# A change to a kernel

A Trainium2 kernel in Tile for eight cores. Each change is traced through the code before it is run; then its result is given, and at the end why.

## The inputs

From the reference program:

~~~python
D_MODEL = 1024
BATCH = 1
SEQ = 512
DEPTH = 1
N_META = 16
FOURIER_GROUPS = 4
FOURIER_GROUP_DIM = 128
FOURIER_WIDTH = FOURIER_GROUPS * FOURIER_GROUP_DIM
CONV_HEADS = 8
CONV_HEAD_DIM = 64
CONV_WIDTH = CONV_HEADS * CONV_HEAD_DIM
CONV_TAPS = 3
N_BRANCHES = 2
D_FF = 2816
RMS_EPS = 1e-6
IN_COLS = FOURIER_WIDTH + 3 * CONV_WIDTH + N_BRANCHES * D_MODEL
DILATED_PATTERNS = ((128, 1), (512, 4), (2048, 16))
N_GROUPS = len(DILATED_PATTERNS)
HEADS_PER_GROUP = 4
N_HEADS_A = N_GROUPS * HEADS_PER_GROUP
HEAD_DIM = 128
QKV_WIDTH = N_HEADS_A * HEAD_DIM
ATTN_OUT = HEADS_PER_GROUP * HEAD_DIM
CONV_DIM = D_MODEL
CONV_WIDTH_2 = 31
FFN_CONV_WIDTH = 3
N_BUCKETS = 32
MAX_DISTANCE = 2048
IN_WIDTH = 3 * QKV_WIDTH + 2 * CONV_DIM + 2 * D_MODEL
LN_EPS = 1e-5
NEG_INF = -1e30
_drawn_inputs = setup_float32
def setup_float32(seed=0):
    out = dict(first_inputs(seed))
    for name, value in second_inputs(seed + 1).items():
        if name != "x":
            out[name + "_2"] = value
    return out
def setup_float32(seed=0):
    import zlib
    import numpy as np
    out = dict(_drawn_inputs(seed))
    spreads = {}
    factors = {'b_gates': 8.0,
     'conv_b_mix': 7.19,
     'g_mix_post': 3.018,
     'g_ffn_pre': 2.872,
     'conv_b_ffn': 5.981,
     'g_ffn_post': 14.79,
     'b_gate_2': 38.48,
     'conv_ln_b_2': 55.926,
     'ffn_conv_b_2': 23.197,
     'rel_bias_2': 3.258,
     'conv_dw_b_2': 31.187,
     'conv_ln_g_2': 23.206,
     'norm_mix_pre_2': 4.672,
     'norm_mix_post_2': 17.342,
     'norm_ffn_pre_2': 4.257,
     'norm_ffn_post_2': 19.8}
    for name, (base, spread) in spreads.items():
        noise = np.random.default_rng([zlib.crc32(name.encode()), seed]).standard_normal(out[name].shape)
        drawn = base * np.exp(spread * noise) if base else spread * noise
        out[name] = __import__('jax').numpy.asarray(drawn.astype(out[name].dtype))
    for name, factor in factors.items():
        out[name] = (out[name] * factor).astype(out[name].dtype)
    return out
def setup_inputs():
    return {k: jnp.asarray(v).astype(jnp.bfloat16) for k, v in setup_float32(0).items()}
~~~

## The kernel

This version passes the check below.

~~~python
import numpy as np
import ml_dtypes
import concourse.bass as bass
from concourse import mybir
BF = mybir.dt.bfloat16
F32 = mybir.dt.float32
ALU = mybir.AluOpType
ACTF = mybir.ActivationFunctionType
AX = mybir.AxisListType
ET = mybir.EngineType
D = 1024
L1 = 528
NEG = -1e30
GROUP = [list(range(8))]
def input_shard_spec():
    return {
        "w_down": (None, ("core_a", "core_b", "hbm"), None),
        "w_down_2": (None, ("core_a", "core_b", "hbm"), None),
    }
def _bf(a):
    return np.ascontiguousarray(np.asarray(a, np.float32)).astype(ml_dtypes.bfloat16)
def _dft_tables():
    c = np.arange(128)
    ang = 2 * np.pi * ((c[:, None] * c[None, :]) % 128) / 128
    feat = np.concatenate([np.cos(ang), np.sin(ang)], 1) / np.sqrt(128.0)
    t = np.arange(L1)
    seq = np.zeros((2, L1, 2, 264))
    for hf in range(2):
        tp = (15 + 64 * np.arange(8)[:, None] + 33 * hf + np.arange(33)[None, :]).reshape(-1)
        a = 2 * np.pi * ((t[:, None] * tp[None, :]) % L1) / L1
        seq[hf, :, 0] = np.cos(a) / np.sqrt(L1)
        seq[hf, :, 1] = -np.sin(a) / np.sqrt(L1)
    return _bf(feat), _bf(seq.reshape(2 * L1, 528))
def _bucket(dist):
    d = np.maximum(dist, 1).astype(np.float32)
    large = 16 + (np.log(d / np.float32(16)) / np.float32(np.log(2048 / 16)) * np.float32(16)).astype(np.int32)
    large = np.minimum(large, 31)
    return np.where(dist < 16, dist, large)
def _bias_tables():
    dist = 543 - np.arange(800)
    valid = dist >= 0
    b = _bucket(np.maximum(dist, 0))
    onehot = np.zeros((32, 800))
    onehot[b[valid], np.arange(800)[valid]] = 1.0
    mask = np.full((3, 800), NEG)
    mask[0][valid & (dist <= 128)] = 0.0
    mask[1][valid & (dist % 4 == 0)] = 0.0
    mask[2][valid & (dist % 16 == 0)] = 0.0
    return _bf(onehot), _bf(mask)
def kernel(tc, ins, outs):
    nc = tc.nc
    out = outs[0]
    pid = nc.partition_id()
    hf = pid % 2
    g4 = pid // 2
    feat_np, seq_np = _dft_tables()
    onehot_np, mask_np = _bias_tables()
    feat_d = nc.inline_tensor(feat_np, name="feat_tab")
    seq_d = nc.inline_tensor(seq_np, name="seq_tab")
    onehot_d = nc.inline_tensor(onehot_np, name="onehot_tab")
    bmask_d = nc.inline_tensor(mask_np, name="bmask_tab")
    ident_d = nc.inline_tensor(_bf(np.concatenate([np.eye(128), np.eye(128)[::-1]], 1)), name="ident_tab")
    bvec_d = nc.dram_tensor("bvec_scratch", [3, 768], BF)
    sb = tc.sbuf_pool(name="sb", bufs=1)
    psp = tc.psum_pool(name="ps", bufs=8)
    with sb as P, psp as PS:
        def T(shape, dt, name, tag=None):
            return P.tile(shape, dt, name=name, tag=tag or name)
        def bank(dt=F32):
            return PS.tile([128, 512 if dt == F32 else 1024], dt, name="bank", tag="bank")
        mm = nc.tensor.matmul
        V = nc.vector
        A = nc.scalar
        G = nc.gpsimd
        def bc(ap, shape):
            return ap.to_broadcast(shape)
        idf = T([128, 256], BF, "ident")
        ident = idf[:, 0:128]
        flip = idf[:, 128:256]
        ones = T([128, 128], BF, "ones")
        eps6 = T([128, 1], F32, "eps6")
        eps5 = T([128, 1], F32, "eps5")
        V.memset(ones[:], 1.0)
        V.memset(eps6[:], 1e-6)
        V.memset(eps5[:], 1e-5)
        xt = T([128, 5, D], BF, "xt", "xt")
        x2 = ins["x"][0]
        for i in range(4):
            (nc.sync if i % 2 == 0 else nc.scalar).dma_start(out=xt[:, i, :], in_=x2[128 * i:128 * i + 128, :])
        nc.sync.dma_start(out=xt[0:16, 4, :], in_=ins["meta_tokens"][:, :])
        nc.scalar.dma_start(out=idf[:], in_=ident_d[:, :])
        v0 = T([14, 128], BF, "v0")
        def vrow(dst, row, src, n):
            G.dma_start(out=dst[row:row + n, :], in_=src)
        def r8(name):
            return ins[name][0].rearrange("(k p) -> k p", p=128)
        vrow(v0, 0, r8("g_mix_pre"), 8)
        def wcols(t, src, off, n):
            nc.sync.dma_start(
                out=t, in_=src[:, bass.ds(off, n)].rearrange("(k p) n -> p k n", p=128)
            )
        w1 = ins["w_in"][0]
        w1s = {}
        w1t = T([128, 6, 8, 128], BF, "w1t", "w1t")
        for nm, off in (("u", g4 * 128), ("c", g4 * 128 + 512), ("v", g4 * 128 + 1536), ("b", g4 * 128 + 1024),
                        ("g0", pid * 128 + 2048), ("g1", pid * 128 + 3072)):
            w1s[nm] = w1t[:, len(w1s)]
            wcols(w1s[nm], w1, off, 128)
        for i in range(2):
            vrow(v0, 8 + i, ins["b_gates"][:, bass.ds(pid * 128 + 1024 * i, 128)], 1)
        vrow(v0, 10, ins["conv_w_mix"][0][:, bass.ds(g4 * 128, 128)], 3)
        vrow(v0, 13, ins["conv_b_mix"][:, bass.ds(g4 * 128, 128)], 1)
        feat = T([128, 256], BF, "feat")
        nc.scalar.dma_start(out=feat[:], in_=feat_d[:, :])
        seq = T([128, 5, 2, 264], BF, "seq")
        nc.sync.dma_start(
            out=seq[:, 0:4], in_=seq_d[bass.ds(hf * L1, 512), :].rearrange("(i p) (a t) -> p i a t", p=128, a=2)
        )
        nc.sync.dma_start(
            out=seq[0:16, 4], in_=seq_d[bass.ds(hf * L1 + 512, 16), :].rearrange("p (a t) -> p a t", a=2)
        )
        xo = T([66, D], BF, "xo")
        V.memset(xo[64:66, :], 0.0)
        nc.sync.dma_start(out=xo[0:1, :], in_=ins["meta_tokens"][15:16, :])
        nc.sync.dma_start(out=xo[1:65, :], in_=x2[bass.ds(pid * 64, 64), :])
        def wfull(src, kt, name, tag):
            t = T([128, kt, D], BF, name, tag)
            nc.sync.dma_start(out=t[:], in_=src.rearrange("(k p) n -> p k n", p=128))
            return t
        def wup_load(src, name):
            t = T([128, 8, 2, 352], BF, name, "wup")
            for a in range(2):
                nc.sync.dma_start(
                    out=t[:, :, a, :],
                    in_=src[:, bass.ds(pid * 352 + 2816 * a, 352)].rearrange("(k p) n -> p k n", p=128),
                )
            return t
        def wdown_load(src, name):
            t = T([128, 3, D], BF, name, "wdown")
            nc.sync.dma_start(out=t[:, 0:2, :], in_=src[0:256, :].rearrange("(k p) n -> p k n", p=128))
            nc.sync.dma_start(out=t[0:96, 2, :], in_=src[256:352, :])
            return t
        wf = wfull(ins["w_fourier"][0], 4, "wf", "w4a")
        wc = wfull(ins["w_conv_out"][0], 4, "wc", "w4b")
        wo1 = wfull(ins["w_out"][0], 8, "wo1", "w8")
        wup1 = wup_load(ins["w_up"][0], "wup1")
        wdn1 = wdown_load(ins["w_down"][0], "wdn1")
        v1 = T([106, 128], BF, "v1")
        gnames = ["g_mix_post", "g_ffn_pre", "g_ffn_post", "norm_mix_pre_2", "norm_mix_post_2", "norm_ffn_pre_2",
                  "norm_ffn_post_2", "conv_ln_g_2", "conv_ln_b_2"]
        for i, nm in enumerate(gnames):
            vrow(v1, 8 * i, r8(nm), 8)
        vrow(v1, 72, ins["conv_dw_w_2"][0][:, bass.ds(pid * 128, 128)], 31)
        vrow(v1, 103, ins["conv_dw_b_2"][:, bass.ds(pid * 128, 128)], 1)
        for i in range(2):
            vrow(v1, 104 + i, ins["b_gate_2"][:, bass.ds(pid * 128 + 1024 * i, 128)], 1)
        v2 = T([16, 352], BF, "v2")
        for b, (wn, bn) in enumerate((("conv_w_ffn", "conv_b_ffn"), ("ffn_conv_w_2", "ffn_conv_b_2"))):
            for a in range(2):
                G.dma_start(out=v2[8 * b + 4 * a:8 * b + 4 * a + 3, :], in_=ins[wn][0][:, bass.ds(pid * 352 + 2816 * a, 352)])
                G.dma_start(out=v2[8 * b + 4 * a + 3:8 * b + 4 * a + 4, :], in_=ins[bn][:, bass.ds(pid * 352 + 2816 * a, 352)])
        relb = T([32, 12], BF, "relb")
        G.dma_start(out=relb[:], in_=ins["rel_bias_2"][:, :])
        onehot = T([32, 768], BF, "onehot")
        G.dma_start(out=onehot[:], in_=onehot_d[:, bass.ds(32 - hf * 32, 768)])
        bmask = T([3, 768], BF, "bmask")
        G.dma_start(out=bmask[:], in_=bmask_d[:, bass.ds(32 - hf * 32, 768)])
        w2 = ins["w_in_2"][0]
        w2q = None
        w2k = T([128, 8, 3, 128], BF, "w2k")
        w2v = T([128, 8, 3, 128], BF, "w2v")
        w2r = {nm: T([128, 8, 128], BF, "w2" + nm) for nm in ("cv", "cg", "ga", "gc")}
        for nm, off in (("cv", 4608), ("cg", 5632)):
            wcols(w2r[nm][:], w2, pid * 128 + off, 128)
        for t, base in ((w2k, 1536), (w2v, 3072),):
            for g in range(3):
                wcols(t[:, :, g, :], w2, g4 * 128 + (base + 512 * g), 128)
        for nm, off in (("ga", 6656), ("gc", 7680)):
            wcols(w2r[nm][:], w2, pid * 128 + off, 128)
        wpw = wfull(ins["conv_pw_w_2"][0], 8, "wpw", "w8b")
        def a2a(dst, src, pattern):
            with tc.collective(replica_groups=GROUP, shared_outs=[dst], sems=1) as cc:
                inc = cc.remote_dma_broadcast_einops(dst, src, remote_sem=cc.sems[0], rearrange=pattern)
                cc.wait_inc(cc.sems[0], inc, acquire=[dst])
        def agather(dst, src, pattern):
            with tc.collective(replica_groups=GROUP, shared_outs=[dst], sems=1) as cc:
                inc = cc.remote_dma_broadcast_einops(dst, src, remote_sem=cc.sems[0], repeat=pattern)
                cc.wait_inc(cc.sems[0], inc, acquire=[dst])
        ss = T([128, 5], F32, "ss")
        V.memset(ss[:], 1024.0)
        junk = T([128, D], BF, "junk", "fT")
        for i in range(5):
            n = 128 if i < 4 else 16
            A.activation(junk[:n, :], xt[:n, i, :], ACTF.Square, accum_out=ss[:n, i:i + 1])
        std0 = T([128, 5], F32, "std0")
        A.activation(std0[:], ss[:], ACTF.Sqrt, bias=eps6[:], scale=1.0 / D)
        rst0 = T([128, 5], F32, "rst0")
        V.reciprocal(rst0[:], std0[:])
        xn = xt
        for i in range(5):
            n = 128 if i < 4 else 16
            V.tensor_scalar(xn[:n, i, :], xt[:n, i, :], rst0[:n, i:i + 1], None, ALU.mult)
        def transpose_vec(src, rows, cols, name):
            ps = bank(BF)
            nc.tensor.transpose(ps[:cols, :rows], src, ident[:rows, :rows])
            t = T([128, rows], F32, name)
            V.tensor_copy(t[:cols, :], ps[:cols, :rows])
            return t
        c0 = transpose_vec(v0[:], 14, 128, "c0")
        hT = T([128, 8, 530], BF, "hT", "big_e")
        V.memset(hT[:, :, 528:530], 0.0)
        for dt in range(8):
            ps = bank(BF)
            for i in (4, 0, 1, 2, 3):
                n = 128 if i < 4 else 16
                col = 0 if i == 4 else 16 + 128 * i
                nc.tensor.transpose(ps[:, col:col + n], xn[:n, i, 128 * dt:128 * dt + 128], ident[:n, :n])
            if dt % 2 == 0:
                A.activation(hT[:, dt, 0:528], ps[:, 0:528], ACTF.Copy, scale=c0[:, dt:dt + 1])
            else:
                V.tensor_scalar(hT[:, dt, 0:528], ps[:, 0:528], c0[:, dt:dt + 1], None, ALU.mult)
        def win(base, steps):
            return bass.AP(base.tensor, base.offset, [list(base.ap[0])] + [list(s) for s in steps])
        hTw = T([128, 8, 8, 35], BF, "hTw")
        for k in range(8):
            V.tensor_copy(hTw[:, k], win(hT[:, k, bass.ds(hf * 33 + 14, 483)], [(64, 8), (1, 35)]))
        uT = T([128, L1], BF, "uT", "ubuf0")
        for h in range(2):
            ps = bank()
            for k in range(8):
                mm(ps[:, :264], w1s["u"][:, k, :], hT[:, k, 264 * h:264 * h + 264], start=k == 0, stop=k == 7)
            A.activation(uT[:, 264 * h:264 * h + 264], ps[:, :264], ACTF.Copy)
        pq = T([128, 5, 256], BF, "pq", "kT")
        for i0 in (0, 2, 4):
            ps = bank()
            for i in range(i0, min(i0 + 2, 5)):
                n = 128 if i < 4 else 16
                mm(ps[:n, 256 * (i - i0):256 * (i - i0) + 256], uT[:, 128 * i:128 * i + n], feat[:], start=True, stop=True)
            if i0 < 4:
                V.tensor_copy(pq[:, i0:i0 + 2, :], ps[:, :].rearrange("p (a b) -> p a b", a=2))
            else:
                V.tensor_copy(pq[:16, 4, :], ps[:16, :256])
        s1 = T([128, 8, 198], BF, "s1")
        hg1 = {}
        def cvb(nm, a, n):
            ps = bank()
            w = n * 8
            for k in range(8):
                mm(ps[:, :w], w1s[nm][:, k, :], hTw[:, k, :, a:a + n], start=k == 0, stop=k == 7)
            return ps[:, :w].rearrange("p (s f) -> p s f", s=8)
        pc = cvb("c", 0, 35)
        csb = T([128, 8, 35], F32, "csb", "uacc0")
        A.activation(csb[:], pc, ACTF.Copy)
        pv = cvb("v", 0, 35)
        cv = T([128, 8, 35], F32, "cv", "uacc2")
        V.tensor_tensor(cv[:], csb[:], pv, ALU.mult)
        acc = T([128, 8, 33], F32, "acc1", "uacc1")
        V.tensor_scalar(acc[:], cv[:, :, 0:33], c0[:, 10:11], c0[:, 13:14], ALU.mult, ALU.add)
        V.scalar_tensor_tensor(acc[:], cv[:, :, 1:34], c0[:, 11:12], acc[:], ALU.mult, ALU.add)
        V.scalar_tensor_tensor(acc[:], cv[:, :, 2:35], c0[:, 12:13], acc[:], ALU.mult, ALU.add)
        pb = cvb("b", 1, 33)
        V.tensor_tensor(s1[:, :, 33:66], acc[:], pb, ALU.mult)
        psy = bank()
        for i in range(5):
            n = 128 if i < 4 else 16
            for a in range(2):
                mm(psy[:, :264], pq[:n, i, 128 * a:128 * a + 128], seq[:n, i, a, :], start=(i == 0 and a == 0), stop=(i == 4 and a == 1))
        V.tensor_copy(s1[:, :, 0:33], psy[:, :264].rearrange("p (s f) -> p s f", s=8))
        for gi in range(2):
            for h in range(2):
                ps = bank()
                for k in range(8):
                    mm(ps[:, :264], w1s["g%d" % gi][:, k, :], win(hT[:, k, 15 + 256 * h:15 + 256 * h + 258], [(64, 4), (1, 66)]),
                       start=k == 0, stop=k == 7)
                A.activation(s1[:, 4 * h:4 * h + 4, 66 + 66 * gi:132 + 66 * gi], ps[:, :264].rearrange("p (s f) -> p s f", s=4),
                             ACTF.Sigmoid, bias=c0[:, 8 + gi:9 + gi])
        e1 = T([128, 8, 198], BF, "e1")
        a2a(e1[:], s1[:], "R p S f -> S p R f")
        c1 = transpose_vec(v1[:], 106, 128, "c1")
        def gv(name):
            i = gnames.index(name)
            return c1[:, 8 * i:8 * i + 8]
        c2 = T([128, 3, 16], F32, "c2")
        for i, n in enumerate((128, 128, 96)):
            ps = bank(BF)
            nc.tensor.transpose(ps[:n, :16], v2[:, 128 * i:128 * i + n], ident[:16, :16])
            V.tensor_copy(c2[:n, i, :], ps[:n, :16])
        res = T([128, 8, 66], F32, "res", "resA")
        for q in range(2):
            ps = bank(BF)
            for d4 in range(4):
                dt = 4 * q + d4
                nc.tensor.transpose(ps[:, 66 * d4:66 * d4 + 66], xo[:, 128 * dt:128 * dt + 128], ident[:66, :66])
            V.tensor_copy(res[:, 4 * q:4 * q + 4, :], ps[:, :264].rearrange("p (a b) -> p a b", a=4))
        def stat(sq, n, eps, name):
            ps = bank()
            for k in range(8):
                mm(ps[:, :n], ones[:], sq[:, k, :], start=k == 0, stop=k == 7)
            st = T([128, n], F32, name + "s", "std%d" % n)
            A.activation(st[:], ps[:, :n], ACTF.Sqrt, bias=eps[:], scale=1.0 / D)
            rs = T([128, n], F32, name + "r", "rstd%d" % n)
            V.reciprocal(rs[:], st[:])
            return rs
        def post_norm_add(halves, n, gpost, res_in, name, res_off=0):
            sq = T([128, 8, n], BF, name + "sq", "sq")
            t1 = T([128, 8, n], F32, name + "t1", "tC")
            for h in range(2):
                A.activation(sq[:, 4 * h:4 * h + 4, :], halves[h], ACTF.Square)
                V.tensor_tensor(t1[:, 4 * h:4 * h + 4, :], halves[h], bc(gpost[:, 4 * h:4 * h + 4].unsqueeze(2), [128, 4, n]), ALU.mult)
            rs = stat(sq, n, eps6, name)
            V.tensor_tensor(t1[:], t1[:], bc(rs[:].unsqueeze(1), [128, 8, n]), ALU.mult)
            new = T([128, 8, n], F32, name + "res", {"n1": "resB", "n3": "resA", "n5": "resB", "n7": "resA"}[name])
            V.tensor_tensor(new[:], t1[:], res_in, ALU.add)
            return new
        def pre_norm(r, n, gpre, dst, name):
            sq = T([128, 8, n], BF, name + "sq", "sq")
            A.activation(sq[:], r[:], ACTF.Square)
            hg = T([128, 8, n], F32, name + "hg", "tD")
            G.tensor_tensor(hg[:], r[:], bc(gpre.unsqueeze(2), [128, 8, n]), ALU.mult)
            rs = stat(sq, n, eps6, name)
            V.tensor_tensor(dst, hg[:], bc(rs[:].unsqueeze(1), [128, 8, n]), ALU.mult)
        def tok_mm(w, kts, rhs, n):
            halves = []
            for h in range(2):
                ps = bank()
                for d4 in range(4):
                    dt = 4 * h + d4
                    for k in range(kts):
                        mm(ps[:, n * d4:n * d4 + n], w[:, k, 128 * dt:128 * dt + 128], rhs(k), start=k == 0, stop=k == kts - 1)
                halves.append(ps[:, :4 * n].rearrange("p (a b) -> p a b", a=4))
            return halves
        ya = tok_mm(wf, 4, lambda k: e1[:, 2 * k:2 * k + 2, 0:33], 66)
        yb = tok_mm(wc, 4, lambda k: e1[:, 2 * k:2 * k + 2, 33:66], 66)
        mg1 = T([128, 8, 66], BF, "mg1", "mg")
        ma = T([128, 8, 66], F32, "ma1", "tA")
        mb = T([128, 8, 66], F32, "mb1", "tB")
        for h in range(2):
            sl = slice(4 * h, 4 * h + 4)
            V.tensor_tensor(ma[:, sl, :], e1[:, sl, 66:132], ya[h], ALU.mult)
            V.tensor_tensor(mb[:, sl, :], e1[:, sl, 132:198], yb[h], ALU.mult)
            V.tensor_tensor(mg1[:, sl, :], ma[:, sl, :], mb[:, sl, :], ALU.add)
        mx = tok_mm(wo1, 8, lambda k: mg1[:, k, :], 66)
        r1 = post_norm_add(mx, 66, gv("g_mix_post"), res[:], "n1")
        h2 = T([128, 8, 66], BF, "h2", "hs")
        pre_norm(r1, 66, gv("g_ffn_pre"), h2[:], "n2")
        e2 = T([128, 8, 8, 66], BF, "e2", "big_e")
        agather(e2[:].rearrange("p r k f -> p r (k f)"), h2[:].rearrange("p k f -> p (k f)"), "R p f -> S p R f")
        def ffn(wup, wdn, rhs, n, evac, blk, name):
            fT = T([128, 3, 512], BF, name + "f", "fT")
            msz = (128, 128, 96)
            for i in range(3):
                m = msz[i]
                accs = []
                for a in range(2):
                    buf = T([128, 514], BF, name + "buf%d%d" % (i, a), "ubuf%d" % (2 * (i % 2) + a))
                    for h in range(2):
                        ps = bank()
                        for k in range(8):
                            mm(ps[:m, :4 * n], wup[:, k, a, 128 * i:128 * i + m], rhs(k, h), start=k == 0, stop=k == 7)
                        evac(buf, ps, m, h)
                    cc = c2[:, i, 8 * blk + 4 * a:8 * blk + 4 * a + 4]
                    ac = T([128, 512], F32, name + "acc%d%d" % (i, a), "uacc%d" % (2 * (i % 2) + a))
                    G.tensor_scalar(ac[:m, :], buf[:m, 0:512], cc[:m, 0:1], cc[:m, 3:4], ALU.mult, ALU.add)
                    V.scalar_tensor_tensor(ac[:m, :], buf[:m, 1:513], cc[:m, 1:2], ac[:m, :], ALU.mult, ALU.add)
                    V.scalar_tensor_tensor(ac[:m, :], buf[:m, 2:514], cc[:m, 2:3], ac[:m, :], ALU.mult, ALU.add)
                    accs.append(ac)
                ge = T([128, 512], BF, name + "ge%d" % i, "ge%d" % (i % 2))
                A.activation(ge[:m, :], accs[0][:m, :], ACTF.Gelu_apprx_tanh)
                V.tensor_tensor(fT[:m, i, :], ge[:m, :], accs[1][:m, :], ALU.mult)
            sd = T([128, 8, 8, 64], BF, name + "sd", "xt")
            for dt in range(8):
                ps = bank()
                for i in range(3):
                    m = msz[i]
                    mm(ps[:, :], wdn[:m, i, 128 * dt:128 * dt + 128], fT[:m, i, :], start=i == 0, stop=i == 2)
                src = ps[:, :].rearrange("p (s f) -> p s f", s=8)
                if dt % 2 == 0:
                    A.activation(sd[:, :, dt, :], src, ACTF.Copy)
                else:
                    V.tensor_copy(sd[:, :, dt, :], src)
            rd = T([128, 8, 8, 64], BF, name + "rd", "big_r")
            a2a(rd[:].rearrange("p r k f -> p r (k f)"), sd[:].rearrange("p s k f -> p s (k f)"), "R p S f -> S p R f")
            halves = []
            for h in range(2):
                ps = bank()
                for r in range(8):
                    mm(ps[:, :256], ident[:], rd[:, r, 4 * h:4 * h + 4, :].rearrange("p k f -> p (k f)"), start=r == 0, stop=r == 7)
                halves.append(ps[:, :256].rearrange("p (a b) -> p a b", a=4))
            return halves
        def evac1(buf, ps, m, h):
            v = ps[:m, :264].rearrange("p (s f) -> p s f", s=4)
            A.activation(buf[:m, 1 + 256 * h:257 + 256 * h].rearrange("p (s f) -> p s f", s=4), v[:, :, 1:65], ACTF.Copy)
            if h == 0:
                V.tensor_copy(buf[:m, 0:1], v[:, 0, 0:1])
            else:
                V.memset(buf[:m, 513:514], 0.0)
        def evac2(buf, ps, m, h):
            A.activation(buf[:m, 2 + 256 * h:258 + 256 * h], ps[:m, :256], ACTF.Copy)
            if h == 0:
                V.memset(buf[:m, 0:2], 0.0)
        f1 = ffn(wup1, wdn1, lambda k, h: e2[:, 4 * h:4 * h + 4, k, :], 66, evac1, 0, "f1")
        r2 = post_norm_add(f1, 64, gv("g_ffn_post"), r1[:, :, 1:65], "n3")
        h3 = T([128, 8, 64], BF, "h3", "hs")
        pre_norm(r2, 64, gv("norm_mix_pre_2"), h3[:], "n4")
        e4 = T([128, 8, 8, 64], BF, "e4", "big_e")
        agather(e4[:].rearrange("p r k f -> p r (k f)"), h3[:].rearrange("p k f -> p (k f)"), "R p f -> S p R f")
        wat = wfull(ins["w_attn_out_2"][0], 4, "wat", "w4a")
        w2q = T([128, 8, 3, 128], BF, "w2q", "w4b")
        for g in range(3):
            wcols(w2q[:, :, g, :], w2, g4 * 128 + 512 * g, 128)
        wo2 = wfull(ins["w_out_2"][0], 8, "wo2", "w8")
        wup2 = wup_load(ins["w_up_2"][0], "wup2")
        wdn2 = wdown_load(ins["w_down_2"][0], "wdn2")
        bv = T([3, 768], BF, "bv")
        for h in range(2):
            ps = bank()
            rel3 = win(relb[:, bass.ds(g4, 9)], [(4, 3)])
            mm(ps[:3, :384], rel3, onehot[:, 384 * h:384 * h + 384], start=True, stop=True)
            V.tensor_tensor(bv[:, 384 * h:384 * h + 384], ps[:3, :384], bmask[:, 384 * h:384 * h + 384], ALU.add)
        nc.sync.dma_start(out=bvec_d[:, :], in_=bv[:])
        KR = {(0, 0): (0, 256), (0, 1): (0, 256), (0, 2): (0, 256), (1, 0): (128, 384), (1, 1): (0, 512), (1, 2): (0, 512)}
        btab = {}
        for (t, g), (k0, kn) in KR.items():
            bt = T([128, kn], BF, "bt%d%d" % (t, g))
            o = 288 - 256 * t + k0
            base = bvec_d[g:g + 1, o:o + 1]
            nc.sync.dma_start(out=bt[:], in_=bass.AP(base.tensor, base.offset, [[64, 4], [1, 32], [1, kn]]))
            btab[t, g] = bt
        diag = T([128, 31, 128], BF, "diag", "w1t")
        for k in range(31):
            G.tensor_scalar(diag[:, k, :], ident[:], c1[:, 72 + k:73 + k], 0.0, ALU.mult, ALU.add)
        def proj(w, rhs, n=512):
            ps = bank()
            for k in range(8):
                mm(ps[:, :n], w(k), rhs(k), start=k == 0, stop=k == 7)
            return ps
        full = lambda k: e4[:, :, k, :]
        s5 = T([128, 8, 224], BF, "s5", "s1")
        pg = proj(lambda k: w2r["cg"][:, k, :], full)
        sg = T([128, 512], F32, "sg", "uacc0")
        A.activation(sg[:], pg[:, :], ACTF.Sigmoid)
        pvv = proj(lambda k: w2r["cv"][:, k, :], full)
        cb = T([128, 542], BF, "cb")
        V.memset(cb[:, 0:30], 0.0)
        V.tensor_tensor(cb[:, 30:542], sg[:], pvv[:, :], ALU.mult)
        for i, nm in enumerate(("ga", "gc")):
            ps = proj(lambda k: w2r[nm][:, k, :], full)
            A.activation(s5[:, :, 96 + 64 * i:160 + 64 * i], ps[:, :].rearrange("p (s f) -> p s f", s=8), ACTF.Sigmoid,
                         bias=c1[:, 104 + i:105 + i])
        hq = T([128, 8, 8, 32], BF, "hq", "hTw")
        V.tensor_copy(hq[:].rearrange("p s k f -> p (s k) f"), e4[:].rearrange("p s k f -> p (s k) f")[:, :, bass.ds(hf * 32, 32)])
        h3T = T([128, 8, 8, 64], BF, "h3T", "big_r")
        for k2 in range(2):
            V.tensor_copy(h3T[:, 4 * k2:4 * k2 + 4].rearrange("p k r f -> p r k f"), e4[:, :, 4 * k2:4 * k2 + 4, :])
        kT = T([128, 3, 512], BF, "kT")
        qT = T([128, 3, 256], BF, "qT")
        vt = T([128, 4, 384], BF, "vt")
        for g in range(3):
            ps = proj(lambda k: w2k[:, k, g, :], full)
            A.activation(kT[:, g, :], ps[:, :], ACTF.Copy)
            ps = proj(lambda k: w2q[:, k, g, :], lambda k: hq[:, :, k, :], 256)
            V.tensor_scalar(qT[:, g, :], ps[:, :256], float(128 ** -0.5), None, ALU.mult)
        for i in range(4):
            ps = bank()
            for k in range(8):
                mm(ps[:, :384], h3T[:, k, 2 * i:2 * i + 2, :].rearrange("p r f -> p (r f)"), w2v[:, k].rearrange("p g n -> p (g n)"), start=k == 0, stop=k == 7)
            V.tensor_copy(vt[:, i, :], ps[:, :384])
        ptt = T([128, 2, 11, 128], BF, "ptt", "seq")
        for t in range(2):
            banks = []
            mxs = T([128, 3], F32, "mxs%d" % t)
            for g in range(3):
                k0, kn = KR[t, g]
                ps = bank()
                mm(ps[:, :kn], flip[:], btab[t, g][:], start=True, stop=False)
                mm(ps[:, :kn], qT[:, g, 128 * t:128 * t + 128], kT[:, g, k0:k0 + kn], start=False, stop=True)
                V.reduce_max(mxs[:, g:g + 1], ps[:, :kn], AX.X)
                banks.append(ps)
            ngm = T([128, 1], F32, "ngm%d" % t)
            V.tensor_reduce(ngm[:], mxs[:], AX.X, ALU.max, negate=True)
            sums = T([128, 3], F32, "sums%d" % t)
            tiles = []
            pt = ptt[:, t]
            for g in range(3):
                k0, kn = KR[t, g]
                pr = T([128, 512], BF, "pr%d%d" % (t, g), "pr%d" % g)
                A.activation(pr[:, :kn], banks[g][:, :kn], ACTF.Exp, bias=ngm[:], accum_out=sums[:, g:g + 1])
                pst = bank(BF)
                nk = kn // 128
                for b in range(nk):
                    nc.tensor.transpose(pst[:, 128 * b:128 * b + 128], pr[:, 128 * b:128 * b + 128], ident[:])
                V.tensor_copy(pt[:, len(tiles):len(tiles) + nk, :], pst[:, :kn].rearrange("p (a b) -> p a b", a=nk))
                for b in range(nk):
                    tiles.append((g, k0 // 128 + b))
            den = T([128, 1], F32, "den%d" % t)
            V.reduce_sum(den[:], sums[:], AX.X)
            rden = T([128, 1], F32, "rden%d" % t)
            V.reciprocal(rden[:], den[:])
            po = bank()
            for i, (g, kb) in enumerate(tiles):
                mm(po[:, :128], pt[:, i, :], vt[:, kb, 128 * g:128 * g + 128], start=i == 0, stop=i == len(tiles) - 1)
            ob = T([128, 128], BF, "ob%d" % t)
            V.tensor_scalar(ob[:], po[:, :128], rden[:], None, ALU.mult)
            pot = bank(BF)
            nc.tensor.transpose(pot[:, :128], ob[:], ident[:])
            V.tensor_copy(s5[:, 4 * t:4 * t + 4, 0:32], pot[:, :128].rearrange("p (s f) -> p s f", s=4))
        psc = bank()
        for k in range(31):
            mm(psc[:, :], diag[:, k, :], cb[:, k:k + 512], start=k == 0, stop=k == 30)
        A.activation(s5[:, :, 32:96], psc[:, :].rearrange("p (s f) -> p s f", s=8), ACTF.Identity, bias=c1[:, 103:104])
        e5 = T([128, 8, 224], BF, "e5", "e1")
        a2a(e5[:], s5[:], "R p S f -> S p R f")
        craw = e5[:, :, 32:96]
        psm = bank()
        for k in range(8):
            mm(psm[:, :64], ones[:], craw[:, k, :], start=k == 0, stop=k == 7)
        mean = T([128, 64], F32, "mean")
        A.activation(mean[:], psm[:, :64], ACTF.Copy, scale=1.0 / D)
        xc = T([128, 8, 64], F32, "xc", "tA")
        V.tensor_tensor(xc[:], craw, bc(mean[:].unsqueeze(1), [128, 8, 64]), ALU.subtract)
        sqc = T([128, 8, 64], BF, "sqc", "sq")
        A.activation(sqc[:], xc[:], ACTF.Square)
        xg = T([128, 8, 64], F32, "xg", "tB")
        G.tensor_tensor(xg[:], xc[:], bc(gv("conv_ln_g_2").unsqueeze(2), [128, 8, 64]), ALU.mult)
        rsc = stat(sqc, 64, eps5, "ln")
        V.tensor_tensor(xg[:], xg[:], bc(rsc[:].unsqueeze(1), [128, 8, 64]), ALU.mult)
        V.tensor_tensor(xg[:], xg[:], bc(gv("conv_ln_b_2").unsqueeze(2), [128, 8, 64]), ALU.add)
        cs = T([128, 8, 64], BF, "cs")
        A.activation(cs[:], xg[:], ACTF.Silu)
        ya2 = tok_mm(wat, 4, lambda k: e5[:, 2 * k:2 * k + 2, 0:32], 64)
        yc2 = tok_mm(wpw, 8, lambda k: cs[:, k, :], 64)
        mg2 = T([128, 8, 64], BF, "mg2", "mg")
        ma2 = T([128, 8, 64], F32, "ma2", "tA")
        mb2 = T([128, 8, 64], F32, "mb2", "tB")
        for h in range(2):
            sl = slice(4 * h, 4 * h + 4)
            V.tensor_tensor(ma2[:, sl, :], e5[:, sl, 96:160], ya2[h], ALU.mult)
            V.tensor_tensor(mb2[:, sl, :], e5[:, sl, 160:224], yc2[h], ALU.mult)
            V.tensor_tensor(mg2[:, sl, :], ma2[:, sl, :], mb2[:, sl, :], ALU.add)
        mx2 = tok_mm(wo2, 8, lambda k: mg2[:, k, :], 64)
        r3 = post_norm_add(mx2, 64, gv("norm_mix_post_2"), r2[:], "n5")
        h4 = T([128, 8, 64], BF, "h4", "hs")
        pre_norm(r3, 64, gv("norm_ffn_pre_2"), h4[:], "n6")
        e6 = T([128, 8, 8, 64], BF, "e6", "big_e")
        agather(e6[:].rearrange("p r k f -> p r (k f)"), h4[:].rearrange("p k f -> p (k f)"), "R p f -> S p R f")
        f2 = ffn(wup2, wdn2, lambda k, h: e6[:, 4 * h:4 * h + 4, k, :], 64, evac2, 1, "f2")
        r4 = post_norm_add(f2, 64, gv("norm_ffn_post_2"), r3[:], "n7")
        rb = T([128, 8, 64], BF, "rb")
        A.activation(rb[:], r4[:], ACTF.Copy)
        ps = bank(BF)
        for dt in range(8):
            nc.tensor.transpose(ps[:64, 128 * dt:128 * dt + 128], rb[:, dt, :], ident[:])
        fin = T([64, D], BF, "fin", "xo")
        V.tensor_copy(fin[:], ps[:64, :])
        ef = T([64, 8, D], BF, "ef", "w8")
        agather(ef[:], fin[:], "R p f -> S p R f")
        nc.sync.dma_start(out=out[0].rearrange("(r p) f -> p r f", p=64), in_=ef[:])
~~~

## The check

Each version is built for the chip and then run in the instruction-level simulator with its race detector on. The run must end, and the outputs must be finite and agree with the reference within bounds. A version can fail by a data race, a semaphore race, a deadlock, NaN or inf, wrong values, a read of memory that it has not written, or a refusal by the build. The simulator fills memory that was never written with NaN and refuses most reads of bytes that still belong to an earlier tile. Tile gives a tile its slot at its first write; tiles of one tag take their slots in the order in which the code first writes them, while other ready work may be reordered; a deadlock over slots is found when the kernel is built. The race detector takes semaphore waits and drains, with what follows from them, as order. Queue order serves between TensorE's matmuls and transposes, except in the row-tile case below; on another engine it does not order a compute instruction's write after an earlier compute instruction's read, whatever the distance. It also counts as data races, when nothing orders them, two engines on one PSUM bank and 32-partition quadrant, reads included; two matmuls from different row tiles of one tiling mode into one bank and quadrant; and two Pool instructions in which different Q7 cores both read or both write the same 16 partitions, the cores being counted from each operand's start partition. A wait on an engine's compute instruction covers its earlier compute instructions. Most reads of SBUF or PSUM bytes last written under another tensor's name are refused, padding included.

## Change 1, to the kernel above

~~~diff
--- before.py
+++ after.py
@@ -4,6 +4,7 @@
 from concourse import mybir
 BF = mybir.dt.bfloat16
 F32 = mybir.dt.float32
+HF = mybir.dt.float16
 ALU = mybir.AluOpType
 ACTF = mybir.ActivationFunctionType
 AX = mybir.AxisListType
@@ -30,7 +31,7 @@
         a = 2 * np.pi * ((t[:, None] * tp[None, :]) % L1) / L1
         seq[hf, :, 0] = np.cos(a) / np.sqrt(L1)
         seq[hf, :, 1] = -np.sin(a) / np.sqrt(L1)
-    return _bf(feat), _bf(seq.reshape(2 * L1, 528))
+    return feat.astype(np.float16), seq.reshape(2 * L1, 528).astype(np.float16)
 def _bucket(dist):
     d = np.maximum(dist, 1).astype(np.float32)
     large = 16 + (np.log(d / np.float32(16)) / np.float32(np.log(2048 / 16)) * np.float32(16)).astype(np.int32)
@@ -76,11 +77,10 @@
             return ap.to_broadcast(shape)
         idf = T([128, 256], BF, "ident")
         ident = idf[:, 0:128]
+        identh = T([128, 128], HF, "identh")
         flip = idf[:, 128:256]
-        ones = T([128, 128], BF, "ones")
         eps6 = T([128, 1], F32, "eps6")
         eps5 = T([128, 1], F32, "eps5")
-        V.memset(ones[:], 1.0)
         V.memset(eps6[:], 1e-6)
         V.memset(eps5[:], 1e-5)
         xt = T([128, 5, D], BF, "xt", "xt")
@@ -89,6 +89,9 @@
             (nc.sync if i % 2 == 0 else nc.scalar).dma_start(out=xt[:, i, :], in_=x2[128 * i:128 * i + 128, :])
         nc.sync.dma_start(out=xt[0:16, 4, :], in_=ins["meta_tokens"][:, :])
         nc.scalar.dma_start(out=idf[:], in_=ident_d[:, :])
+        V.tensor_copy(identh[:], ident)
+        onesh = T([128, 128], HF, "onesh")
+        V.memset(onesh[:], 1.0)
         v0 = T([14, 128], BF, "v0")
         def vrow(dst, row, src, n):
             G.dma_start(out=dst[row:row + n, :], in_=src)
@@ -110,9 +113,9 @@
             vrow(v0, 8 + i, ins["b_gates"][:, bass.ds(pid * 128 + 1024 * i, 128)], 1)
         vrow(v0, 10, ins["conv_w_mix"][0][:, bass.ds(g4 * 128, 128)], 3)
         vrow(v0, 13, ins["conv_b_mix"][:, bass.ds(g4 * 128, 128)], 1)
-        feat = T([128, 256], BF, "feat")
+        feat = T([128, 256], HF, "feat")
         nc.scalar.dma_start(out=feat[:], in_=feat_d[:, :])
-        seq = T([128, 5, 2, 264], BF, "seq")
+        seq = T([128, 5, 2, 264], HF, "seq")
         nc.sync.dma_start(
             out=seq[:, 0:4], in_=seq_d[bass.ds(hf * L1, 512), :].rearrange("(i p) (a t) -> p i a t", p=128, a=2)
         )
@@ -177,7 +180,6 @@
                 wcols(t[:, :, g, :], w2, g4 * 128 + (base + 512 * g), 128)
         for nm, off in (("ga", 6656), ("gc", 7680)):
             wcols(w2r[nm][:], w2, pid * 128 + off, 128)
-        wpw = wfull(ins["conv_pw_w_2"][0], 8, "wpw", "w8b")
         def a2a(dst, src, pattern):
             with tc.collective(replica_groups=GROUP, shared_outs=[dst], sems=1) as cc:
                 inc = cc.remote_dma_broadcast_einops(dst, src, remote_sem=cc.sems[0], rearrange=pattern)
@@ -196,7 +198,7 @@
         A.activation(std0[:], ss[:], ACTF.Sqrt, bias=eps6[:], scale=1.0 / D)
         rst0 = T([128, 5], F32, "rst0")
         V.reciprocal(rst0[:], std0[:])
-        xn = xt
+        xn = T([128, 5, D], HF, "xn", "w8b")
         for i in range(5):
             n = 128 if i < 4 else 16
             V.tensor_scalar(xn[:n, i, :], xt[:n, i, :], rst0[:n, i:i + 1], None, ALU.mult)
@@ -207,30 +209,30 @@
             V.tensor_copy(t[:cols, :], ps[:cols, :rows])
             return t
         c0 = transpose_vec(v0[:], 14, 128, "c0")
-        hT = T([128, 8, 530], BF, "hT", "big_e")
+        hT = T([128, 8, 530], HF, "hT", "big_e")
         V.memset(hT[:, :, 528:530], 0.0)
         for dt in range(8):
-            ps = bank(BF)
+            ps = bank(HF)
             for i in (4, 0, 1, 2, 3):
                 n = 128 if i < 4 else 16
                 col = 0 if i == 4 else 16 + 128 * i
-                nc.tensor.transpose(ps[:, col:col + n], xn[:n, i, 128 * dt:128 * dt + 128], ident[:n, :n])
+                nc.tensor.transpose(ps[:, col:col + n], xn[:n, i, 128 * dt:128 * dt + 128], identh[:n, :n])
             if dt % 2 == 0:
                 A.activation(hT[:, dt, 0:528], ps[:, 0:528], ACTF.Copy, scale=c0[:, dt:dt + 1])
             else:
                 V.tensor_scalar(hT[:, dt, 0:528], ps[:, 0:528], c0[:, dt:dt + 1], None, ALU.mult)
         def win(base, steps):
             return bass.AP(base.tensor, base.offset, [list(base.ap[0])] + [list(s) for s in steps])
-        hTw = T([128, 8, 8, 35], BF, "hTw")
+        hTw = T([128, 8, 8, 35], HF, "hTw")
         for k in range(8):
             V.tensor_copy(hTw[:, k], win(hT[:, k, bass.ds(hf * 33 + 14, 483)], [(64, 8), (1, 35)]))
-        uT = T([128, L1], BF, "uT", "ubuf0")
+        uT = T([128, L1], HF, "uT", "ubuf0")
         for h in range(2):
             ps = bank()
             for k in range(8):
                 mm(ps[:, :264], w1s["u"][:, k, :], hT[:, k, 264 * h:264 * h + 264], start=k == 0, stop=k == 7)
             A.activation(uT[:, 264 * h:264 * h + 264], ps[:, :264], ACTF.Copy)
-        pq = T([128, 5, 256], BF, "pq", "kT")
+        pq = T([128, 5, 256], HF, "pq", "kT")
         for i0 in (0, 2, 4):
             ps = bank()
             for i in range(i0, min(i0 + 2, 5)):
@@ -240,7 +242,7 @@
                 V.tensor_copy(pq[:, i0:i0 + 2, :], ps[:, :].rearrange("p (a b) -> p a b", a=2))
             else:
                 V.tensor_copy(pq[:16, 4, :], ps[:16, :256])
-        s1 = T([128, 8, 198], BF, "s1")
+        s1 = T([128, 8, 198], HF, "s1")
         hg1 = {}
         def cvb(nm, a, n):
             ps = bank()
@@ -274,7 +276,7 @@
                        start=k == 0, stop=k == 7)
                 A.activation(s1[:, 4 * h:4 * h + 4, 66 + 66 * gi:132 + 66 * gi], ps[:, :264].rearrange("p (s f) -> p s f", s=4),
                              ACTF.Sigmoid, bias=c0[:, 8 + gi:9 + gi])
-        e1 = T([128, 8, 198], BF, "e1")
+        e1 = T([128, 8, 198], HF, "e1")
         a2a(e1[:], s1[:], "R p S f -> S p R f")
         c1 = transpose_vec(v1[:], 106, 128, "c1")
         def gv(name):
@@ -295,14 +297,14 @@
         def stat(sq, n, eps, name):
             ps = bank()
             for k in range(8):
-                mm(ps[:, :n], ones[:], sq[:, k, :], start=k == 0, stop=k == 7)
+                mm(ps[:, :n], onesh[:], sq[:, k, :], start=k == 0, stop=k == 7)
             st = T([128, n], F32, name + "s", "std%d" % n)
             A.activation(st[:], ps[:, :n], ACTF.Sqrt, bias=eps[:], scale=1.0 / D)
             rs = T([128, n], F32, name + "r", "rstd%d" % n)
             V.reciprocal(rs[:], st[:])
             return rs
         def post_norm_add(halves, n, gpost, res_in, name, res_off=0):
-            sq = T([128, 8, n], BF, name + "sq", "sq")
+            sq = T([128, 8, n], HF, name + "sq", "sq")
             t1 = T([128, 8, n], F32, name + "t1", "tC")
             for h in range(2):
                 A.activation(sq[:, 4 * h:4 * h + 4, :], halves[h], ACTF.Square)
@@ -313,7 +315,7 @@
             V.tensor_tensor(new[:], t1[:], res_in, ALU.add)
             return new
         def pre_norm(r, n, gpre, dst, name):
-            sq = T([128, 8, n], BF, name + "sq", "sq")
+            sq = T([128, 8, n], HF, name + "sq", "sq")
             A.activation(sq[:], r[:], ACTF.Square)
             hg = T([128, 8, n], F32, name + "hg", "tD")
             G.tensor_tensor(hg[:], r[:], bc(gpre.unsqueeze(2), [128, 8, n]), ALU.mult)
@@ -331,7 +333,7 @@
             return halves
         ya = tok_mm(wf, 4, lambda k: e1[:, 2 * k:2 * k + 2, 0:33], 66)
         yb = tok_mm(wc, 4, lambda k: e1[:, 2 * k:2 * k + 2, 33:66], 66)
-        mg1 = T([128, 8, 66], BF, "mg1", "mg")
+        mg1 = T([128, 8, 66], HF, "mg1", "mg")
         ma = T([128, 8, 66], F32, "ma1", "tA")
         mb = T([128, 8, 66], F32, "mb1", "tB")
         for h in range(2):
@@ -341,18 +343,18 @@
             V.tensor_tensor(mg1[:, sl, :], ma[:, sl, :], mb[:, sl, :], ALU.add)
         mx = tok_mm(wo1, 8, lambda k: mg1[:, k, :], 66)
         r1 = post_norm_add(mx, 66, gv("g_mix_post"), res[:], "n1")
-        h2 = T([128, 8, 66], BF, "h2", "hs")
+        h2 = T([128, 8, 66], HF, "h2", "hs")
         pre_norm(r1, 66, gv("g_ffn_pre"), h2[:], "n2")
-        e2 = T([128, 8, 8, 66], BF, "e2", "big_e")
+        e2 = T([128, 8, 8, 66], HF, "e2", "big_e")
         agather(e2[:].rearrange("p r k f -> p r (k f)"), h2[:].rearrange("p k f -> p (k f)"), "R p f -> S p R f")
         def ffn(wup, wdn, rhs, n, evac, blk, name):
-            fT = T([128, 3, 512], BF, name + "f", "fT")
+            fT = T([128, 3, 512], HF, name + "f", "fT")
             msz = (128, 128, 96)
             for i in range(3):
                 m = msz[i]
                 accs = []
                 for a in range(2):
-                    buf = T([128, 514], BF, name + "buf%d%d" % (i, a), "ubuf%d" % (2 * (i % 2) + a))
+                    buf = T([128, 514], HF, name + "buf%d%d" % (i, a), "ubuf%d" % (2 * (i % 2) + a))
                     for h in range(2):
                         ps = bank()
                         for k in range(8):
@@ -364,10 +366,10 @@
                     V.scalar_tensor_tensor(ac[:m, :], buf[:m, 1:513], cc[:m, 1:2], ac[:m, :], ALU.mult, ALU.add)
                     V.scalar_tensor_tensor(ac[:m, :], buf[:m, 2:514], cc[:m, 2:3], ac[:m, :], ALU.mult, ALU.add)
                     accs.append(ac)
-                ge = T([128, 512], BF, name + "ge%d" % i, "ge%d" % (i % 2))
+                ge = T([128, 512], HF, name + "ge%d" % i, "ge%d" % (i % 2))
                 A.activation(ge[:m, :], accs[0][:m, :], ACTF.Gelu_apprx_tanh)
                 V.tensor_tensor(fT[:m, i, :], ge[:m, :], accs[1][:m, :], ALU.mult)
-            sd = T([128, 8, 8, 64], BF, name + "sd", "xt")
+            sd = T([128, 8, 8, 64], HF, name + "sd", "xt")
             for dt in range(8):
                 ps = bank()
                 for i in range(3):
@@ -378,13 +380,13 @@
                     A.activation(sd[:, :, dt, :], src, ACTF.Copy)
                 else:
                     V.tensor_copy(sd[:, :, dt, :], src)
-            rd = T([128, 8, 8, 64], BF, name + "rd", "big_r")
+            rd = T([128, 8, 8, 64], HF, name + "rd", "big_r")
             a2a(rd[:].rearrange("p r k f -> p r (k f)"), sd[:].rearrange("p s k f -> p s (k f)"), "R p S f -> S p R f")
             halves = []
             for h in range(2):
                 ps = bank()
                 for r in range(8):
-                    mm(ps[:, :256], ident[:], rd[:, r, 4 * h:4 * h + 4, :].rearrange("p k f -> p (k f)"), start=r == 0, stop=r == 7)
+                    mm(ps[:, :256], identh[:], rd[:, r, 4 * h:4 * h + 4, :].rearrange("p k f -> p (k f)"), start=r == 0, stop=r == 7)
                 halves.append(ps[:, :256].rearrange("p (a b) -> p a b", a=4))
             return halves
         def evac1(buf, ps, m, h):
@@ -400,10 +402,11 @@
                 V.memset(buf[:m, 0:2], 0.0)
         f1 = ffn(wup1, wdn1, lambda k, h: e2[:, 4 * h:4 * h + 4, k, :], 66, evac1, 0, "f1")
         r2 = post_norm_add(f1, 64, gv("g_ffn_post"), r1[:, :, 1:65], "n3")
-        h3 = T([128, 8, 64], BF, "h3", "hs")
+        h3 = T([128, 8, 64], HF, "h3", "hs")
         pre_norm(r2, 64, gv("norm_mix_pre_2"), h3[:], "n4")
-        e4 = T([128, 8, 8, 64], BF, "e4", "big_e")
+        e4 = T([128, 8, 8, 64], HF, "e4", "big_e")
         agather(e4[:].rearrange("p r k f -> p r (k f)"), h3[:].rearrange("p k f -> p (k f)"), "R p f -> S p R f")
+        wpw = wfull(ins["conv_pw_w_2"][0], 8, "wpw", "w8b")
         wat = wfull(ins["w_attn_out_2"][0], 4, "wat", "w4a")
         w2q = T([128, 8, 3, 128], BF, "w2q", "w4b")
         for g in range(3):
@@ -435,26 +438,26 @@
                 mm(ps[:, :n], w(k), rhs(k), start=k == 0, stop=k == 7)
             return ps
         full = lambda k: e4[:, :, k, :]
-        s5 = T([128, 8, 224], BF, "s5", "s1")
+        s5 = T([128, 8, 224], HF, "s5", "s1")
         pg = proj(lambda k: w2r["cg"][:, k, :], full)
         sg = T([128, 512], F32, "sg", "uacc0")
         A.activation(sg[:], pg[:, :], ACTF.Sigmoid)
         pvv = proj(lambda k: w2r["cv"][:, k, :], full)
-        cb = T([128, 542], BF, "cb")
+        cb = T([128, 542], HF, "cb")
         V.memset(cb[:, 0:30], 0.0)
         V.tensor_tensor(cb[:, 30:542], sg[:], pvv[:, :], ALU.mult)
         for i, nm in enumerate(("ga", "gc")):
             ps = proj(lambda k: w2r[nm][:, k, :], full)
             A.activation(s5[:, :, 96 + 64 * i:160 + 64 * i], ps[:, :].rearrange("p (s f) -> p s f", s=8), ACTF.Sigmoid,
                          bias=c1[:, 104 + i:105 + i])
-        hq = T([128, 8, 8, 32], BF, "hq", "hTw")
+        hq = T([128, 8, 8, 32], HF, "hq", "hTw")
         V.tensor_copy(hq[:].rearrange("p s k f -> p (s k) f"), e4[:].rearrange("p s k f -> p (s k) f")[:, :, bass.ds(hf * 32, 32)])
-        h3T = T([128, 8, 8, 64], BF, "h3T", "big_r")
+        h3T = T([128, 8, 8, 64], HF, "h3T", "big_r")
         for k2 in range(2):
             V.tensor_copy(h3T[:, 4 * k2:4 * k2 + 4].rearrange("p k r f -> p r k f"), e4[:, :, 4 * k2:4 * k2 + 4, :])
-        kT = T([128, 3, 512], BF, "kT")
-        qT = T([128, 3, 256], BF, "qT")
-        vt = T([128, 4, 384], BF, "vt")
+        kT = T([128, 3, 512], HF, "kT")
+        qT = T([128, 3, 256], HF, "qT")
+        vt = T([128, 4, 384], HF, "vt")
         for g in range(3):
             ps = proj(lambda k: w2k[:, k, g, :], full)
             A.activation(kT[:, g, :], ps[:, :], ACTF.Copy)
@@ -465,7 +468,7 @@
             for k in range(8):
                 mm(ps[:, :384], h3T[:, k, 2 * i:2 * i + 2, :].rearrange("p r f -> p (r f)"), w2v[:, k].rearrange("p g n -> p (g n)"), start=k == 0, stop=k == 7)
             V.tensor_copy(vt[:, i, :], ps[:, :384])
-        ptt = T([128, 2, 11, 128], BF, "ptt", "seq")
+        ptt = T([128, 2, 11, 128], HF, "ptt", "seq")
         for t in range(2):
             banks = []
             mxs = T([128, 3], F32, "mxs%d" % t)
@@ -483,12 +486,12 @@
             pt = ptt[:, t]
             for g in range(3):
                 k0, kn = KR[t, g]
-                pr = T([128, 512], BF, "pr%d%d" % (t, g), "pr%d" % g)
+                pr = T([128, 512], HF, "pr%d%d" % (t, g), "pr%d" % g)
                 A.activation(pr[:, :kn], banks[g][:, :kn], ACTF.Exp, bias=ngm[:], accum_out=sums[:, g:g + 1])
-                pst = bank(BF)
+                pst = bank(HF)
                 nk = kn // 128
                 for b in range(nk):
-                    nc.tensor.transpose(pst[:, 128 * b:128 * b + 128], pr[:, 128 * b:128 * b + 128], ident[:])
+                    nc.tensor.transpose(pst[:, 128 * b:128 * b + 128], pr[:, 128 * b:128 * b + 128], identh[:])
                 V.tensor_copy(pt[:, len(tiles):len(tiles) + nk, :], pst[:, :kn].rearrange("p (a b) -> p a b", a=nk))
                 for b in range(nk):
                     tiles.append((g, k0 // 128 + b))
@@ -499,37 +502,37 @@
             po = bank()
             for i, (g, kb) in enumerate(tiles):
                 mm(po[:, :128], pt[:, i, :], vt[:, kb, 128 * g:128 * g + 128], start=i == 0, stop=i == len(tiles) - 1)
-            ob = T([128, 128], BF, "ob%d" % t)
+            ob = T([128, 128], HF, "ob%d" % t)
             V.tensor_scalar(ob[:], po[:, :128], rden[:], None, ALU.mult)
-            pot = bank(BF)
-            nc.tensor.transpose(pot[:, :128], ob[:], ident[:])
+            pot = bank(HF)
+            nc.tensor.transpose(pot[:, :128], ob[:], identh[:])
             V.tensor_copy(s5[:, 4 * t:4 * t + 4, 0:32], pot[:, :128].rearrange("p (s f) -> p s f", s=4))
         psc = bank()
         for k in range(31):
             mm(psc[:, :], diag[:, k, :], cb[:, k:k + 512], start=k == 0, stop=k == 30)
         A.activation(s5[:, :, 32:96], psc[:, :].rearrange("p (s f) -> p s f", s=8), ACTF.Identity, bias=c1[:, 103:104])
-        e5 = T([128, 8, 224], BF, "e5", "e1")
+        e5 = T([128, 8, 224], HF, "e5", "e1")
         a2a(e5[:], s5[:], "R p S f -> S p R f")
         craw = e5[:, :, 32:96]
         psm = bank()
         for k in range(8):
-            mm(psm[:, :64], ones[:], craw[:, k, :], start=k == 0, stop=k == 7)
+            mm(psm[:, :64], onesh[:], craw[:, k, :], start=k == 0, stop=k == 7)
         mean = T([128, 64], F32, "mean")
         A.activation(mean[:], psm[:, :64], ACTF.Copy, scale=1.0 / D)
         xc = T([128, 8, 64], F32, "xc", "tA")
         V.tensor_tensor(xc[:], craw, bc(mean[:].unsqueeze(1), [128, 8, 64]), ALU.subtract)
-        sqc = T([128, 8, 64], BF, "sqc", "sq")
+        sqc = T([128, 8, 64], HF, "sqc", "sq")
         A.activation(sqc[:], xc[:], ACTF.Square)
         xg = T([128, 8, 64], F32, "xg", "tB")
         G.tensor_tensor(xg[:], xc[:], bc(gv("conv_ln_g_2").unsqueeze(2), [128, 8, 64]), ALU.mult)
         rsc = stat(sqc, 64, eps5, "ln")
         V.tensor_tensor(xg[:], xg[:], bc(rsc[:].unsqueeze(1), [128, 8, 64]), ALU.mult)
         V.tensor_tensor(xg[:], xg[:], bc(gv("conv_ln_b_2").unsqueeze(2), [128, 8, 64]), ALU.add)
-        cs = T([128, 8, 64], BF, "cs")
+        cs = T([128, 8, 64], HF, "cs")
         A.activation(cs[:], xg[:], ACTF.Silu)
         ya2 = tok_mm(wat, 4, lambda k: e5[:, 2 * k:2 * k + 2, 0:32], 64)
         yc2 = tok_mm(wpw, 8, lambda k: cs[:, k, :], 64)
-        mg2 = T([128, 8, 64], BF, "mg2", "mg")
+        mg2 = T([128, 8, 64], HF, "mg2", "mg")
         ma2 = T([128, 8, 64], F32, "ma2", "tA")
         mb2 = T([128, 8, 64], F32, "mb2", "tB")
         for h in range(2):
@@ -539,9 +542,9 @@
             V.tensor_tensor(mg2[:, sl, :], ma2[:, sl, :], mb2[:, sl, :], ALU.add)
         mx2 = tok_mm(wo2, 8, lambda k: mg2[:, k, :], 64)
         r3 = post_norm_add(mx2, 64, gv("norm_mix_post_2"), r2[:], "n5")
-        h4 = T([128, 8, 64], BF, "h4", "hs")
+        h4 = T([128, 8, 64], HF, "h4", "hs")
         pre_norm(r3, 64, gv("norm_ffn_pre_2"), h4[:], "n6")
-        e6 = T([128, 8, 8, 64], BF, "e6", "big_e")
+        e6 = T([128, 8, 8, 64], HF, "e6", "big_e")
         agather(e6[:].rearrange("p r k f -> p r (k f)"), h4[:].rearrange("p k f -> p (k f)"), "R p f -> S p R f")
         f2 = ffn(wup2, wdn2, lambda k, h: e6[:, 4 * h:4 * h + 4, k, :], 64, evac2, 1, "f2")
         r4 = post_norm_add(f2, 64, gv("norm_ffn_post_2"), r3[:], "n7")
~~~

### Trace

1. Hunks in diff order.
- `HF = mybir.dt.float16` is added. The DFT tables become numpy float16.
- `identh` [128,128] HF is new; `ones` BF goes; `onesh` HF is new, with one copy and one memset.
- `feat` and `seq` become HF.
- The `wpw` load moves from before the first statistics to after the e4 gather.
- `xn` becomes a separate HF tile [128,5,1024] under tag `w8b`.
- `hT`, its transpose banks, `hTw`, `uT`, `pq`, `s1` and `e1` become HF.
- `stat` uses `onesh`; `sq` becomes HF in both norms.
- `mg1`, `h2`, `e2`, `fT`, `buf`, `ge`, `sd`, `rd`, `h3` and `e4` become HF; the sum over `rd` uses `identh`.
- `s5`, `cb`, `hq`, `h3T`, `kT`, `qT`, `vt`, `ptt`, `pr`, `pst`, `ob`, `pot`, `e5`, `sqc`, `cs`, `mg2`, `h4` and `e6` become HF.

2. Does `identh` have a written source? `nc.scalar.dma_start(out=idf[:], ...)` stands before `V.tensor_copy(identh[:], ident)`. All 128 columns of `ident` come from that DMA, and Tile adds the wait. `onesh` is filled whole. Any `ones[` left over? Its two readers were `stat` and `psm`, and both now say `onesh[:]`.

3. DMA dtypes. HWDGE may not cast. `feat_d` is float16 into HF `feat`; `seq_d` is float16 into both parts of `seq`. The collectives pair s1/e1, h2/e2, sd/rd, h3/e4, s5/e5 and h4/e6, all HF on both sides. `fin`/`ef` stay BF, and `out` receives BF. `bv`, `bvec_d` and `btab` stay BF. No DMA casts.

4. Transposes write the input dtype uncast.
- `xn` HF goes to `bank(HF)` with `identh[:n,:n]`.
- `pr` HF goes to `pst = bank(HF)` with `identh`, and `ob` to `pot` likewise.
- `v0`, `v1`, `v2`, `xo` and `rb` remain BF, with `ident` and `bank(BF)`.
- `bank(HF)` takes the else arm: 1024 × 2 = 2048 B, one bank.

The five `xn` transposes start at columns 0, 16, 144, 272 and 400 with even counts, so each pair of 2-byte slots is an aligned word. The last ends at 528, within 1024.

5. Matmuls now mix BF and HF: `w1s["u"]` with `hT`, `wf` with `e1`, `wup` with `e2`, `diag` with `cb`, and `h3T` (stationary, HF) with `w2v`. Is that legal? Both operands are 2-byte and neither is fp32, so the fp32 weight path is not involved. The Trainium skill names no rule that ties one 16-bit format to the other. PSUM output remains fp32. No printed line shows a refusal; this stays the builder risk. `uT` with `feat`, `pq` with `seq`, `qT` with `kT`, and `pt` with `vt` are HF pairs; `flip` with `btab` is a BF pair.

6. Tag `w8b`, one buffer. The first write is `xn`, five `tensor_scalar` calls; its last readers are the `hT` transposes. The second writer is the `wpw` DMA, now traced after the e4 gather. Can its wait close a cycle? The sync-queue loads before it (`wf` to `w2r`) do not depend on its slot, and the `hT` transposes need only `xn`, `identh` and banks. So the release comes first and nothing before it needs `wpw`. The first reader is `yc2`, after the load in code. The slot is 16384 B against 10240 B for `xn`, so it does not grow.

7. Tag `xt`: `xt` is now read by Square and by the `xn` scaling, then freed; `sd` takes the slot later. The previous in-place form had the same owners in the same order. Is `xn[16:, 4]` read unwritten? Scaling and transposes use n = 16 for i = 4, so no.

8. Space. Bytes per partition, rounded to 32:
- ident through seq 30016 (identh 256, onesh 256, xt 10240, w1t 12288, seq tag 5632).
- xo 2048, w4a+w4b 16384, w8 16384, wup 11264, wdown 6144, giving 82240.
- v1, v2, relb 992; onehot+bmask 3072; w2k+w2v 12288; w2r 8192; w8b 16384, giving 123168.
- ss, std0, rst0 96; fT 3072; c0 64; big_e 8480; hTw 4480; ubufs 4224; kT 3072; s1 3584; uaccs 8192; e1 3584; c1+c2 640, giving 162656.
- res 4224; std/rstd 1088; sq 1056; tA..tD 8448; mg+hs 2112; ge 2048; big_r 8192; bv 1536; bt 4352, giving 195712.
- cb 1088; qT+vt 4608; small columns 320; pr 3072; ob 512; mean, cs, rb 2304, giving 207616.

The usable size is about 208 KiB, leaving about 5200 B. Growth is only `identh`'s 256 B.

9. Does anything exceed 65504 in HF? The mask -1e30 lives in `bmask`, `bv` and `btab` (BF), and reaches fp32 PSUM through `flip`; it is never stored in HF. `pr` is exp of at most 0, so it is at most 1. DFT entries are at most 0.09.

10. Squares overflow above |value| = 256. `stat` feeds on `sq` of `r1`, `r2`, `r3` and of the sublayer outputs. Base draws are left out. If the gains are near one before scaling, `r2` has spread about 15 and `r3` about sqrt(15² + 17²) = 23. Five and a half sigma is about 127, square 16000, below 65504. A value of 256 would need eleven sigma.

11. FFN 2 starts from `h4` with gain about 4.3. With weights that preserve scale, each branch is about 4, and the `fT` product is tens, a few hundred at the tail. After `w_down` the sum has spread near 13, with tails around 80, square 6400. `sd` holds a partial of that. `cs` after `conv_ln_g_2` × 23 reaches about 130. `craw` squared is centred and small. These depend on unseen draws, but margins are several-fold.

12. Underflow. HF subnormals step at about 6e-8. Squares of values near 0.01 are 1e-4, and eps 1e-6 or 1e-5 masks smaller ones. HF has three more mantissa bits than BF, so rounding error falls in the normal range.

13. Engine rules. VectorE and ScalarE write HF only to SBUF; the HF banks are written by TensorE and read by those two. `G.tensor_scalar` reads `buf` HF in SBUF and writes fp32; no PSUM operand reaches GpSimd. The copy into `identh` and the `onesh` memset are VectorE writes to SBUF with later TensorE readers, ordered by Tile's dependencies. Bank tag order is unaltered: no `bank()` call is added or removed.

14. Weighing. No order, slot, name or shape fault appears. The riskiest new access is the HF `sq` of `r3`, whose range is closed only by estimate; next is the BF-by-HF matmul. The riskiest new slot sharing, `xn` before `wpw`, closes on the load standing after `agather(e4...)`. The forecast is a pass, with overflow or a dtype refusal as the remaining doubts.

Verdict before the run: it passes the check (chance of passing: 83 in 100).

### Result

The version passed the check.

## Why change 1 passed

A near version deadlocked:

~~~text
concourse.bass_interp.DeadlockException: Deadlock detected!
Tile xn_216 (needed by I-217, InstTensorScalarPtr from kernel.py::205) is waiting for a slot of tag 'w8b' of pool 'sb' (bufs=1); all of that tag's slots are held by wpw_202.
Tile wat_919 (needed by I-920, InstDMACopy from kernel.py::131) is waiting for a slot of tag 'w4a' of pool 'sb' (bufs=1); all of that tag's slots are held by wf_145.
Tile w2q_921 (needed by I-922, InstDMACopy from kernel.py::102) is waiting for a slot of tag 'w4b' of pool 'sb' (bufs=1); all of that tag's slots are held by wc_147.
[cut]
~~~

From that version to this one:

~~~diff
--- before.py
+++ after.py
@@ -181,5 +181,4 @@
         for nm, off in (("ga", 6656), ("gc", 7680)):
             wcols(w2r[nm][:], w2, pid * 128 + off, 128)
-        wpw = wfull(ins["conv_pw_w_2"][0], 8, "wpw", "w8b")
         def a2a(dst, src, pattern):
             with tc.collective(replica_groups=GROUP, shared_outs=[dst], sems=1) as cc:
@@ -408,4 +407,5 @@
         e4 = T([128, 8, 8, 64], HF, "e4", "big_e")
         agather(e4[:].rearrange("p r k f -> p r (k f)"), h3[:].rearrange("p k f -> p (k f)"), "R p f -> S p R f")
+        wpw = wfull(ins["conv_pw_w_2"][0], 8, "wpw", "w8b")
         wat = wfull(ins["w_attn_out_2"][0], 4, "wat", "w4a")
         w2q = T([128, 8, 3, 128], BF, "w2q", "w4b")
~~~

The place most likely to break was tag `w8b`, which has one buffer (`bufs=1`) and two tenants. `xn = T([128, 5, D], HF, "xn", "w8b")` is written before `hT`, and its last readers are the `hT` transposes. `wpw` is read only by `yc2 = tok_mm(wpw, 8, ...)`, far downstream of `hT`. The line that keeps it right is `wpw = wfull(...)` standing after `agather(e4...)`: `xn` takes the slot first, and the transposes free it without needing `wpw`.

The near version traced that load before `xn`. Its message says `xn_216` waits for `w8b`, held by `wpw_202`. `wpw` cannot be released until `yc2` has read it, and `yc2` needs values that descend from `xn`, so the wait is a cycle on every schedule. The other two printed lines are likely consequences: `wat_919` waits on `wf_145` and `w2q_921` on `wc_147`, whose readers `ya` and `yb` take `e1`, which also descends from `xn`.

The deciding rule is that tiles of one tag take the slot in the order of their first writes in the code, and with `bufs=1` the next must wait for the earlier one's last reader. The order of first writes comes from the check's text; the wait for a slot that another tile still holds is what the message shows. In the kernel before the change `xn = xt` protected the early load, since `wpw` had `w8b` to itself.

On a chip. No chip run of this version is shown, and a pass in the simulator leaves that open.

The trace in hindsight. The forecast was right. Step 6 decided it: it set out both tenants of `w8b`, with 10240 B and 16384 B, and closed the cycle on the moved load. The total of 207616 B recounts, as do the transpose columns ending at 528. The result settles, for this builder and simulator, the doubt of step 5 about matmuls with one bf16 and one fp16 operand. It also settles for the test's inputs the range doubts of steps 10 and 11. Those two steps rested on base draws that are not printed, so their spreads and tails were guesses.

To carry over. When a change gives a new tile the tag of a weight that is loaded early, in a pool with `bufs=1`, check which tile is written first and whether the first tenant's last reader depends on the second. A load traced too early then deadlocks even though the slot is large enough.
